# A change to a kernel

A Trainium2 kernel in raw Bass for eight cores. Each change is traced through the code before it is run; then its result is given, and at the end why.

## The inputs

From the reference program:

~~~python
D_MODEL = 1024
BATCH = 1
SEQ = 16384
DEPTH = 1
DEC_BATCH = 2
DEC_SEQ = 8192
PAST_LEN = 128
N_GROUPS = 3
WINDOWS = (128, 512, 2048)
DILATIONS = (1, 4, 16)
HEADS_PER_GROUP = 8
HEAD_DIM = 64
ATTN_WIDTH = HEADS_PER_GROUP * HEAD_DIM
QKV_WIDTH = N_GROUPS * ATTN_WIDTH
CONV_WIDTH = 512
CONV_K = 3
N_BRANCH = 2
IN_WIDTH = 3 * QKV_WIDTH + ATTN_WIDTH + 4 * CONV_WIDTH + N_BRANCH * D_MODEL
RMS_EPS = 1e-6
NEG_BIG = -1e30
kernel_name = "hybrid_dilated_attn_shortconv_encoder"
def setup_inputs(seed: int = 0) -> dict:
    key = jax.random.key(seed)
    ks = jax.random.split(key, 10)
    f32 = jnp.float32
    x_prompt = jax.random.normal(ks[0], (BATCH, SEQ, D_MODEL), f32)
    x_sample = jax.random.normal(ks[1], (DEC_BATCH, DEC_SEQ, D_MODEL), f32)
    norm_g = 1.0 + 0.02 * jax.random.normal(ks[2], (DEPTH, D_MODEL), f32)
    w_in = jax.random.normal(ks[3], (DEPTH, D_MODEL, IN_WIDTH), f32) * D_MODEL ** -0.5
    b_gate = 0.01 * jax.random.normal(ks[4], (DEPTH, N_BRANCH * D_MODEL), f32)
    conv_w = jax.random.normal(ks[5], (DEPTH, CONV_K, CONV_WIDTH), f32) * CONV_K ** -0.5
    w_attn_out = jax.random.normal(ks[6], (DEPTH, ATTN_WIDTH, D_MODEL), f32) * ATTN_WIDTH ** -0.5
    w_conv_out = jax.random.normal(ks[7], (DEPTH, CONV_WIDTH, D_MODEL), f32) * CONV_WIDTH ** -0.5
    w_o = jax.random.normal(ks[8], (DEPTH, D_MODEL, D_MODEL), f32) * D_MODEL ** -0.5
    final_g = 1.0 + 0.02 * jax.random.normal(ks[9], (D_MODEL,), f32)
    return {"x_prompt": x_prompt, "x_sample": x_sample, "norm_g": norm_g, "w_in": w_in,
            "b_gate": b_gate, "conv_w": conv_w, "w_attn_out": w_attn_out,
            "w_conv_out": w_conv_out, "w_o": w_o, "final_g": final_g}
~~~

## The kernel

This version passes the check below. Parts that the changes do not touch are left out, as marked.

~~~python
import contextlib
import heapq
import numpy as np
import ml_dtypes
import concourse.bass as bass
import concourse.mybir as mybir
from concourse.bass_utils import run_bass_kernel_spmd
F32 = mybir.dt.float32
BF16 = mybir.dt.bfloat16
AF = mybir.ActivationFunctionType
ALU = mybir.AluOpType
NCORES = 8
D = 1024
INW = 9216
TOK_CORE = 4096
NHALF = 2
NOWN = 2048
WIN = 4096
XROWS = 6144
EPS = 1e-6
DIL = (1, 4, 16)
VB_T = 192
C_Q, C_K, C_V, C_ZA, C_HC, C_GB, C_GC, C_ZB, C_G = 0, 1536, 3072, 4608, 5120, 5632, 6144, 6656, 7168
CF_HB, CF_CW, CF_FL, CF_BG, CF_MH, CF_EPS = 0, 16, 28, 32, 48, 49
R16 = [4 * (p % 4) + p // 4 for p in range(16)]
SLOT = ({0: 0, 1: 1, 2: 2, 3: 3}, {2: 2, 3: 3, 4: 0, 5: 1})
def _slopes():
    n = 24
    s = 2.0 ** (-8.0 * np.arange(1, n + 1) / n)
    return s.astype(np.float32).reshape(3, 8)
def _tile_off(g):
    idx = np.arange(128)
    if g == 0:
        return 16 * (4 * (idx // 64) + idx % 4) + np.array(R16)[idx % 64 // 4]
    if g == 1:
        return 4 * (16 * (idx // 64) + idx % 16) + idx % 64 // 16
    return idx
def _etab():
    sl = _slopes()
    out = np.zeros((24, 128, 256), np.float32)
    for g in range(3):
        off = _tile_off(g).astype(np.int64)
        for t, base in enumerate((-64, 64)):
            delta = (off[:, None] + base) - off[None, :]
            ad = np.abs(delta)
# ... lines 46 to 51 left out
def _patterns():
    p = np.zeros((128, 6, 64), np.float32)
    for g in range(3):
        lower = _tile_off(g) < 64
        p[:, g, :] = lower[:, None]
        p[:, 3 + g, :] = (~lower)[:, None]
    return p.astype(ml_dtypes.bfloat16).reshape(128, 6 * 64)
class Ref:
    __slots__ = ("a", "cells", "n")
    def __init__(self, a, cells, n):
        self.a = a
        self.cells = cells
        self.n = n
class Buf:
    def __init__(self, space, cell, byte0, ap2d, isz):
        self.space, self.cell, self.byte0, self.isz = space, cell, byte0, isz
        self.t, self.off, self.ps = ap2d.tensor, ap2d.offset, ap2d.ap[0][0]
        self.w = ap2d.ap[1][1]
        self.memo = {}
# ... lines 71 to 87 left out
    def cols(self, c0, n, p0=0, npart=128):
        return self.ap(c0, [[1, n]], p0, npart)
# ... lines 90 to 92 left out
LAT = {"pe": 0.25, "act": 0.12, "dve": 0.12, "pool": 0.6}
class Recorder:
    def __init__(self):
        self.ops = []
        self.lastw = {}
        self.readers = {}
        self.tag = ""
# ... lines 100 to 143 left out
        def offer(o):
            for n in o.engs:
                cand[n].append(o)
# ... lines 147 to 242 left out
def build_program():
    nc = bass.Bass("TRN2", target_bir_lowering=False)
    R = Recorder()
    xw = nc.dram_tensor("xw", [XROWS, D], F32, kind="ExternalInput")
    wblk = nc.dram_tensor("wblk", [88 * 128, 1024], F32, kind="ExternalInput")
    gvec = nc.dram_tensor("gvec", [D], F32, kind="ExternalInput")
    fgvec = nc.dram_tensor("fgvec", [D], F32, kind="ExternalInput")
    cfp_d = nc.dram_tensor("cfp", [128, 32], F32, kind="ExternalInput")
    cbf_d = nc.dram_tensor("cbf", [128, 512], BF16, kind="ExternalInput")
    et_d = nc.dram_tensor("etab", [4 * 128, 1536], BF16, kind="ExternalInput")
    y_d = nc.dram_tensor("y", [TOK_CORE, D], F32, kind="ExternalOutput")
    ck_d = nc.dram_tensor("ck", [12 * 128, 2048], BF16)
    cv_d = nc.dram_tensor("cv", [12 * 128, 16 * VB_T], BF16)
    NSP, NPOOL = 48, 24
    with contextlib.ExitStack() as es:
        def sb(name, shape, dt):
            return es.enter_context(nc.sbuf_tensor(name, shape, dt))
        YB = 119 * 1024
        hnT_t = sb("hnT", [128, 8 * WIN], BF16)
# ... lines 262 to 270 left out
        ps_t = es.enter_context(nc.psum_tensor("ps", [128, 4096], F32))
        sem = {n: es.enter_context(nc.semaphore("s_" + n)) for n in ("pe", "act", "dve", "pool", "rt")}
        for i in range(NSP):
            sem["d_sp%d" % i] = es.enter_context(nc.semaphore("d_sp%d" % i))
        for i in range(NPOOL):
            sem["d_pool%d" % i] = es.enter_context(nc.semaphore("d_pool%d" % i))
        hnT = Buf("hnT", 128, 0, hnT_t[:], 2)
# ... lines 278 to 286 left out
        def yb(kb, nbytes, dt):
            lo = int(kb * 1024)
            assert lo % 32 == 0 and lo + nbytes <= YB, (kb, nbytes)
            a = Y_t[:, lo // 2:(lo + nbytes) // 2]
            if dt == F32:
                a = a.bitcast(F32)
            return Buf("Y", 128, lo, a, 4 if dt == F32 else 2)
# ... lines 294 to 334 left out
        def c_act(n):
            return 0.17 + n * 0.00084
        def c_dve(n):
            return 0.16 + n * 0.00107
        def c_dve2(n):
            return 0.15 + n * 0.00053
        def act(out, in_, func, scale=1.0, bias=None, accum=None):
            kw = {}
            rd, wr = [in_], [out]
            if bias is not None:
                kw["bias"] = bias.a
                rd.append(bias)
            if accum is not None:
                kw["accum_out"] = accum.a
                wr.append(accum)
            R.add("act", [lambda e: e.activation(out=out.a, in_=in_.a, func=func, scale=scale, **kw)],
                  c_act(in_.n) + (0.2 if accum is not None else 0), rd, wr)
        def tt(out, a, b, op, fast=False, eng="dve"):
            R.add(eng, [lambda e: e.tensor_tensor(out=out.a, in0=a.a, in1=b.a, op=op)],
                  c_dve2(out.n) if fast else c_dve(out.n), [a, b], [out])
        def stt(out, a, scalar, b, op0, op1, eng="dve"):
            rd = [a, b]
            sc = scalar
            if isinstance(scalar, Ref):
                rd.append(scalar)
                sc = scalar.a
            R.add(eng, [lambda e: e.scalar_tensor_tensor(out=out.a, in0=a.a, scalar=sc, in1=b.a, op0=op0, op1=op1)],
                  c_dve(out.n), rd, [out])
        def ts(eng, out, a, s1, s2, op0, op1=None, cost=None):
            rd = [a]
            sc1 = s1
            if isinstance(s1, Ref):
                rd.append(s1)
                sc1 = s1.a
            kw = {"op1": op1} if op1 is not None else {}
            R.add(eng, [lambda e: e.tensor_scalar(out=out.a, in0=a.a, scalar1=sc1, scalar2=s2, op0=op0, **kw)],
                  cost if cost is not None else c_dve(out.n), rd, [out])
        def copy(out, in_, engs=("act", "dve"), dcost=None):
            if isinstance(engs, str):
                engs = (engs,)
            costs = tuple(c_act(in_.n) if n == "act" else (dcost or c_dve(in_.n)) for n in engs)
            o = R.add(engs, None, costs, [in_], [out])
            def fn(e):
                if o.eng == "act":
                    return e.activation(out=out.a, in_=in_.a, func=AF.Copy)
                return e.tensor_copy(out=out.a, in_=in_.a)
            o.fns = [fn]
        def mm_cost(n, k):
            return max(n, 64) / 2400.0 + 0.0023
        def pe(mms, writes):
            rd = {}
            for m in mms:
                rd[id(m[1])] = m[1]
                rd[id(m[2])] = m[2]
            fns = [(lambda e, m=m: e.matmul(m[0].a, lhsT=m[1].a, rhs=m[2].a, start=m[3], stop=m[4])) for m in mms]
            R.add("pe", fns, sum(mm_cost(m[2].n, m[5]) for m in mms), list(rd.values()), writes)
# ... lines 391 to 399 left out
                def giving(e, fn=fns[give]):
                    fence["n"] += 1
                    return fn(e).then_inc(sem["rt"], 1)
                def taking(e, fn=fns[take]):
                    return fn(e)._wait_ge(sem["rt"], fence["n"])
# ... lines 405 to 407 left out
        def transposes(pairs, writes):
            rd = {id(i): i for _, i in pairs}
            fns = [(lambda e, o=o, i=i: e.transpose(out=o.a, in_=i.a, identity=ident.a)) for o, i in pairs]
            R.add("pe", fns, 0.0575 * len(pairs), list(rd.values()) + [ident], writes)
        def dma(q, out, in_, reads, writes, us, kind="d"):
            return R.add(q, [lambda e: e.dma_start(out=out, in_=in_)], 0.45 if q == "sp" else 0.6, reads, writes, (kind, us))
        def dma_tr(out, in_, us):
            R.add("sp", [lambda e: e.dma_start_transpose(out=out.a, in_=in_.a)], 1.3, [in_], [out], ("t", us))
        def dram_ref(name, i):
            return Ref(None, frozenset([(name, i)]), 0)
# ... lines 418 to 430 left out
        def own0(h):
            return 64 + 128 * h
        def own_rhs(h, kt, c):
            b = kt * WIN + 1024 * c
            if h == 0:
                return hnT.ap(b + 64, [[256, 4], [1, 128]])
            return hnT.ap(b + 192, [[256, 4], [-192, 2], [1, 64]])
        UNITS = [(0, 0), (0, 1), (0, 2)] + [(hp, g) for hp in (1, 2, 3) for g in (2, 1, 0)]
        FIRST_CONV = (1, 0)
        def unit_group(h, u):
            return 24 * h + u + (h == 0 and u > 0)
        def conv_group(h, ct):
            return 1 if (h, ct) == (0, 0) else 24 * h + 12 + ct
        seq = [None] * 48
        for h in range(NHALF):
            for u, (hp, g) in enumerate(UNITS):
                grp = [c + g * 512 + hp * 128 for c in (C_Q, C_K, C_V)]
                if u % 3 == 1 and hp > 0:
# ... lines 449 to 457 left out
        PLACE = {2: (1, 0, 3)}
        def wload(k, js=range(4), after=(), behind=None):
            if k >= len(seq):
                return
            assert wst["i"] - 1 <= k <= wst["i"]
            wst["i"] = k + 1
            for j in js:
                if j >= len(seq[k]):
                    continue
                col = seq[k][j]
                s = wslot(k, j)
                src = bass.AP(wblk, (col // 128) * 128 * 1024, [[1024, 128], [1, 1024]])
                o = wbf.cols(s * 1024, 1024)
                d = dma("pool", o.a, src, list(after), [o], 1.7)
                if behind is not None:
                    d.deps.add(behind.i)
        def wslot(k, j):
            assert wst["i"] > k
            return 4 * (k % 2) + PLACE.get(k, range(4))[j]
        def w_lhsT(s, kt):
            return wbf.cols(s * 1024 + kt * 128, 128)
        ring = {"r": tuple(range(8)), "i": 0, "at": dict.fromkeys(range(8), 0)}
        def use_bank(b):
            ring["i"] += 1
            ring["at"][b] = ring["i"]
            return b
        def next_bank(among=None):
            return use_bank(min(among or ring["r"], key=lambda b: (ring["at"][b], b)))
        def proj(bk, s, parts):
            mms = []
            for rhs, out in parts:
                for kt in range(8):
                    mms.append((out, w_lhsT(s, kt), rhs(kt), kt == 0, kt == 7, 128))
            pe(mms, [bankv[bk].cols(0, 512)])
        def proj_own(bk, s, h, c, by_block=False):
            if by_block:
                for j in range(4):
                    proj(bk, s, [(lambda kt: hnT.cols(kt * WIN + (4 * c + j) * 256 + 64, 128),
                                  bankv[bk].cols(128 * j, 128))])
                return
            proj(bk, s, [(lambda kt: own_rhs(h, kt, c), bankv[bk].cols(0, 512))])
        R_stat = {"i": 0}
        def stat_pair(np_=128):
            c0 = 2 * (R_stat["i"] % 16)
            R_stat["i"] += 1
            return stat.cols(c0, 1, 0, np_), stat.cols(c0 + 1, 1, 0, np_)
        def root(ms, rs, np_=128):
            mh = cf.cols(CF_MH, 1, 0, np_)
            R.add("pool", [lambda e: e.tensor_tensor(out=rs.a, in0=ms.a, in1=mh.a, op=ALU.pow)], 0.65, [ms, mh], [rs])
            return rs
        def rms_stat(src, junk, np_=128):
            ms, rs = stat_pair(np_)
            act(junk, src, AF.Square, scale=1.0 / 32, accum=ms)
            ts("pool", ms, ms, EPS, None, ALU.add, cost=0.25)
            return root(ms, rs, np_)
        lnc = {}
        def oldest(bufs):
            b = min(bufs, key=lambda b: lnc.get(b, 0))
            lnc[b] = 1 + max(lnc.values(), default=0)
            return b
        def ln_tile(loads, dsts, xts, xns, gb, junk, bank, after=(), kind="late"):
            xt, xn = oldest(xts), oldest(xns)
            x_all, n_all = xt.cols(0, 1024), xn.cols(0, 1024)
            parts = [dram_ref("part%d" % xt.byte0, k) for k in range(len(loads))]
            for k, (row0, dims, p0, np_) in enumerate(loads):
                o = xt.cols(0, 1024, p0, np_)
                d = dma("sp", o.a, bass.AP(xw, row0 * D, [[st * D, n] for st, n in dims] + [[1, D]]), list(after),
# ... lines 525 to 531 left out
            if kind == "d" and bank is None:
                for half, (b, eng) in enumerate(((2, "dve"), (3, "dve"))):
                    c0 = 512 * half
                    pb = bankb[b]
# ... lines 536 to 550 left out
        def load_vec(v, buf):
            o = buf.cols(0, 1024)
            dma("sp", o.a, bass.AP(v, 0, [[0, 128], [1, D]]), [], [o], 1.7)
        def ln_own(p, bank):
            return ln_tile([(16 * 64 + R16[p], [(16, 128)], 0, 128)], [(p * 256 + 64, [[1, 128]], 0, [[1, 128]])],
                    xt0e, xn0, gb0, jk0, bank, kind="d")
        def ln_span(c, i0s, n, bank):
            loads = [(16 * i0 + c, [(16, n), (4, 4)], 4 * n * k, 4 * n) for k, i0 in enumerate(i0s)]
            dsts = [(1024 * c + i0, [[256, 4], [1, n]], 4 * n * k, [[1, 4], [4, n]]) for k, i0 in enumerate(i0s)]
            ln_tile(loads, dsts, xt0, xn0, gb0, jk0, bank)
        def ln_beside():
# ... lines 562 to 574 left out
        def ln_h1(seg, pp, after):
            p = 2 * pp
            to = [(hnT, (p + j) * 256 + SLOT[1][4] * 64, WIN) if seg == 4 else (segV, 64 * (p + j), 1024) for j in range(2)]
            ln_tile([(1024 * seg + R16[p], [(16, 64)], 0, 64), (1024 * seg + R16[p + 1], [(16, 64)], 64, 64)],
                    [to[j] + (64 * j, 64) for j in range(2)], xt1, xn1, gb1, jk1, None, after)
        def seg_in(c):
            copy(hnT.ap(1024 * c + SLOT[1][5] * 64, [[WIN, 8], [256, 4], [1, 64]]),
                 segV.ap(256 * c, [[1024, 8], [64, 4], [1, 64]]), "dve", dcost=1.4)
        NFIRST = (1, 4, 16)
        NKT = (17, 20, 32)
        def tile_dims(g, first, isz):
            if g == 0:
                return 0 if first else 16, [[isz, 1]]
            if g == 1:
                return 0 if first else 4, [[5 * isz, 4]]
            return 0 if first else 16, [[isz, 16]]
# ... lines 591 to 604 left out
        def pieces(h, g, hp, par, k, by_block=(), vt=vtV):
# ... lines 606 to 610 left out
            def setup():
                nf = NFIRST[g]
                ones = {0: [[VB_T // 2, 17 - h]], 1: [[5 * VB_T // 2, 4], [VB_T // 2, 5 - h]],
                        2: [[VB_T // 2, 32 - 16 * h]]}[g]
                t0 = {0: h, 1: h, 2: 16 * h}[g]
                o = vbF[par].ap(t0 * VB_T // 2 + 32, ones + [[1, 32]])
                R.add("pool", [lambda e: e.memset(o.a, 1.0019378662109375)], 0.3 + 0.001 * o.n, [], [o])
                m0, mdims = tile_dims(g, h == 0, VB_T)
                copy(vb_b.ap(m0 * VB_T + 64, mdims + [[1, 64]]), patt.ap((g if h == 0 else 3 + g) * 64, [[0, nf], [1, 64]]),
                     "dve", dcost=0.2 + 0.00027 * 64 * nf)
                if h == 1:
                    carry(1, g, hp, par)
            def piece(s, parts, evac):
                def f():
                    bk = next_bank()
                    proj(bk, s, parts(bankv[bk]))
                    copy(*evac(bankv[bk]))
                return f
            def own(s, c, dst, src):
                def f():
                    bk = next_bank()
                    proj_own(bk, s, h, c, c in by_block)
                    copy(dst, bankv[bk].ap(*src))
                return f
            def tr(t0s, cols):
                def f():
                    bk = next_bank()
                    pb = bankb[bk]
                    n = len(t0s)
                    transposes([(pb.cols(j * 128, 128), vt.cols(c, 128)) for j, c in enumerate(cols)],
                               [pb.cols(0, 1024)])
                    st = t0s[1] - t0s[0] if n > 1 else 1
                    copy(vb_b.ap(t0s[0] * VB_T, [[VB_T * st, n], [128, 2], [1, 64]]),
                         pb.ap(0, [[128, n], [64, 2], [1, 64]]))
                return f
            def tr_dma(t0, n, st, col):
                def f():
                    for hh in range(2):
                        dma_tr(vb_b.ap(t0 * VB_T + 128 * hh, [[VB_T * st, n], [1, 64]]),
                               vt.cols(col, 128 * n, 64 * hh, 64), 0.11 * n)
                return f
            I4 = (0, [[128, 4], [4, 32], [1, 4]])
            FLAT = (0, [[1, 512]])
            if g == 2:
                def keys(half_, c):
                    (pos, n), = runs(h, o0 - 64 + 128 * half_, 128)
                    return piece(sk, lambda bv: [(lambda kt: hnT.ap(kt * WIN + 1024 * c + pos, [[256, 4], [1, 128]]),
                                                  bv.cols(0, 512))],
                                 lambda bv: (kt_b.cols(half_ * 2048 + c * 512, 512), bv.cols(0, 512)))
                def vals(half_, c):
                    def f():
                        bk = next_bank()
                        bv = bankv[bk]
                        mms = []
                        (pos, n), = runs(h, o0 - 64 + 128 * half_, 128)
                        for j in range(4):
                            for kt in range(8):
                                mms.append((bv.cols(j * 128, 128), hnT.cols(kt * WIN + (4 * c + j) * 256 + pos, 128),
                                            w_lhsT(sv, kt), kt == 0, kt == 7, 128))
                        pe(mms, [bv.cols(0, 512)])
                        copy(vb_b.ap((half_ * 16 + 4 * c) * VB_T, [[VB_T, 4], [128, 2], [1, 64]]),
                             bv.ap(0, [[128, 4], [64, 2], [1, 64]]))
# ... lines 673 to 677 left out
            elif g == 1:
                def q_piece(c):
                    def parts(bv):
                        return [(lambda kt, pos=pos, n=n: hnT.ap(kt * WIN + 1024 * c + pos, [[16, n // 16], [256, 4], [1, 16]]),
                                 bv.cols(256 * j, n * 4)) for j, (pos, n) in enumerate(runs(h, o0, 128))]
                    return piece(sq, parts, lambda bv: (qtV[par].cols(c * 512, 512), bv.cols(0, 512)))
                if h == 0:
                    def own1(s, c, buf):
                        return piece(s, lambda bv: [(lambda kt: hnT.ap(kt * WIN + 1024 * c + 64, [[16, 8], [256, 4], [1, 16]]),
                                                     bv.cols(0, 512))],
                                     lambda bv: (buf.cols(640 * c + 64, 512), bv.cols(0, 512)))
                    def edge1(s, buf):
                        return piece(s, lambda bv: [(lambda kt, side=side: hnT.ap(kt * WIN + 48 + 144 * side, [[256, 16], [1, 16]]),
                                                     bv.cols(256 * side, 256)) for side in range(2)],
                                     lambda bv: (buf.ap(0, [[576, 2], [640, 4], [1, 64]]), bv.ap(0, [[256, 2], [64, 4], [1, 64]])))
# ... lines 693 to 699 left out
                    def step1(s, x, buf, col, dims):
                        def parts(bv):
                            out = []
                            for ih in range(2):
                                (pos, _), = runs(h, o0 - 16 + 32 * x + 16 * ih, 16)
                                out.append((lambda kt, pos=pos: hnT.ap(kt * WIN + pos, [[256, 16], [1, 16]]),
                                            bv.ap(64 * ih, [[128, 4], [1, 64]])))
                            return out
                        return piece(s, parts, lambda bv: (buf.ap(col, dims), bv.ap(0, [[128, 4], [1, 128]])))
# ... lines 709 to 714 left out
                def keys0(s, c, buf):
                    def parts(bv):
                        out, off = [], 0
                        for pos, n in runs(h, o0 + 4, 128):
                            out.append((lambda kt, pos=pos, n=n: hnT.ap(kt * WIN + 1024 * c + pos, [[256, 4], [1, n]]),
                                        bv.cols(0, 512) if n == 128 else bv.ap(off, [[128, 4], [1, n]])))
                            off += n
                        return out
                    return piece(s, parts, lambda bv: (buf.ap(128 + 16 * c, [[4, 4], [64, 32], [1, 4]]), bv.ap(*I4)))
                def edge0(s, buf):
                    return piece(s, lambda bv: [(lambda kt: hnT.ap(kt * WIN + o0 - 4, [[256, 16], [132, 2], [1, 4]]),
                                                 bv.cols(0, 128))],
                                 lambda bv: (buf.ap(0, [[4, 16], [33 * 64, 2], [1, 4]]), bv.ap(0, [[8, 16], [4, 2], [1, 4]])))
                def own0_(s, c, buf):
                    return (own(s, c, buf.ap(64 + 16 * c, [[4, 4], [64, 32], [1, 4]]), I4) if h == 0 else keys0(s, c, buf))
                def q0(c):
                    return own(sq, c, qtV[par].ap(16 * c, [[4, 4], [64, 32], [1, 4]]), I4)
# ... lines 732 to 746 left out
            def keep():
                if h == 0:
                    carry(0, g, hp, par)
            rest.append(keep)
            return setup, by_chunk, rest
        def flat(h, u, k):
            hp, g = UNITS[u]
            s, bc, rest = pieces(h, g, hp, u % 2, k)
            return [s] + [p for c in bc for p in c] + rest
        prc = {"i": 0}
        def group(g, par, es_, c, first):
            def tiles(x):
                if g == 0:
                    n = 4 * c + x
                    return n, n, n + 1
                if g == 1:
                    return 4 * c + x, 5 * c + x, 5 * c + x + 1
                return 4 * c + x, 4 * c + x, 16 + 4 * c + x
# ... lines 765 to 767 left out
            def scores():
                mms = []
                for x in range(4):
                    q, lo, hi = tiles(x)
                    for t, kt_ in enumerate((lo, hi)):
                        for hh in range(2):
                            mms.append((bankv[2 + 2 * hh + x // 2].cols((x % 2) * 256 + t * 128, 128),
                                        ktV[par].cols(kt_ * 128, 128, 64 * hh, 64),
                                        qtV[par].cols(q * 128, 128, 64 * hh, 64), True, True, 64))
                return mms
            def probs():
                for hh in range(2):
                    p = pr.cols(hh * 1024, 1024)
                    act(p, bank2[2 + 2 * hh].cols(0, 1024), AF.Exp, scale=0.125)
                    p4 = pr.ap(hh * 1024, [[256, 4], [1, 256]])
                    tt(p4, p4, etv.ap(es_ * 1536 + (g * 2 + hh) * 256, [[0, 4], [1, 256]]), ALU.mult, fast=True)
# ... lines 784 to 816 left out
        def step(grp):
            prev, pend[0] = pend[0], grp
            sc = (grp or prev)[0]()
            if prev is not None:
                prev[4].extend(next_bank((0, 1, 6, 7)) for _ in range(2))
            if prev is None:
                tiled(sc, (2, 3, 4, 5))
# ... lines 824 to 830 left out
        def fin_gate(h, sza, cc, th):
            bk = next_bank()
            bv = bankv[bk].cols(0, 512)
            proj_own(bk, sza, h, cc)
            act(th, bv, AF.Tanh, scale=0.5)
            stt(th, th, 1.0, bv, ALU.add, ALU.mult)
# ... lines 837 to 849 left out
        def fin_both(h, hp, sza, cc):
            th = thV[cc % 2].cols(0, 512)
            fin_gate(h, sza, cc, th)
            fin_rest(hp, cc, th)
        def load_et(i, after=()):
            o = etv.cols((i % 2) * 1536, 1536)
            dma("sp", o.a, bass.AP(et_d, (i % 4) * 128 * 1536, [[1536, 128], [1, 1536]]), list(after), [o], 1.25)
        def masks(h):
            if h == 0:
                ts("dve", patt.cols(0, 192), cbf.cols(0, 192), cf.cols(CF_FL, 1), 1.0, ALU.mult, ALU.add)
            else:
                ts("dve", patt.cols(192, 192), cbf.cols(192, 192), cf.cols(CF_FL + 3, 1), 1.0, ALU.mult, ALU.add)
        def attention(h, more=()):
            fin = []
            for u in range(12):
                hp, g = UNITS[u]
                gi = u % 3
                R.tag = "att%d.%d" % (h, u)
                if gi == 1:
                    if h * 4 + hp + 1 < 8:
                        load_et(h * 4 + hp + 1, [hnT.cols(15 * 256 + 64, 128)] if h + hp == 0 else ())
                k2 = unit_group(h, u + 2)
                if u < 11:
                    wload(k2)
                    nxt = flat(h, u + 1, unit_group(h, u + 1))
                else:
                    nxt = [lambda cc=cc: conv_chunk(h, FIRST_CONV[h], cc) for cc in range(4)]
                per = (len(nxt) + 3) // 4
                for c in range(4):
                    if u == 11 and c == 1:
                        wload(k2, (0, 1, 2))
                    if u == 11 and c == 3:
                        for cc in range(4):
                            fin_gate(h, wslot(unit_group(h, 11), 3), cc, thL[cc].cols(0, 512))
                    step(group(g, u % 2, (h * 4 + hp) % 2, c, gi == 0))
                    if (u, c) in more:
                        more[u, c]()
                    if gi == 0 and fin:
                        fin.pop(0)()
                    for _ in range(per):
                        if nxt:
                            nxt.pop(0)()
                while nxt:
                    nxt.pop(0)()
                if gi == 2 and u < 11:
                    fin = [(lambda cc=cc, hp=hp, k=k2: fin_both(h, hp, wslot(k, 3), cc)) for cc in range(4)]
            wload(k2, (3,))
            step(None)
        cvc = {"i": 0}
        def conv_chunk(h, ct, cc, buf=conv_buf[0], by_block=False):
            CH = [[128, 4], [1, 128]]
# ... lines 901 to 903 left out
            hcs, thb = hcs_[k].cols(0, 512), thb_[k].cols(0, 512)
            bs = [next_bank() for _ in range(4)]
            for b_, j in zip(bs, (0, 1, 3, 2)):
                proj_own(b_, wslot(conv_group(h, ct), j), h, cc, by_block)
            b_hc, b_gc, b_zb, b_gb = (bankv[b_].cols(0, 512) for b_ in bs)
            act(hcs, b_hc, AF.Copy)
            tt(u_.ap(4 * cc * 130 + 1, [[130, 4], [1, 128]]), bankv[bs[1]].ap(0, CH),
               hcs_[k].ap(0, CH), ALU.mult)
            act(thb, b_zb, AF.Tanh, scale=0.5)
            stt(thb, thb, 1.0, b_zb, ALU.add, ALU.mult)
            tt(gz.cols(cc * 512, 512), b_gb, thb, ALU.mult)
        def conv_end(h, ct, buf=conv_buf[0]):
            u_, gz, hcs_, _, ca = buf
            cw = [cf.cols(CF_CW + ct * 3 + k, 1) for k in range(3)]
            beside = u_.ap(129, [[15 * 130 - 129, 2]])
            if h == 0:
                k = cvc["i"] % 2
                cvc["i"] += 1
                b1, b2 = next_bank(), next_bank()
                s_hc, s_gc = (wslot(conv_group(h, ct), j) for j in range(2))
                edge = lambda kt: ex.cols(3 * kt, 3)
                proj(b1, s_hc, [(edge, bankv[b1].cols(0, 3))])
                proj(b2, s_gc, [(edge, bankv[b2].cols(0, 3))])
                hcs = hcs_[k].cols(0, 3)
                act(hcs, bankv[b1].cols(0, 3), AF.Copy)
                tt(beside, bankv[b2].cols(0, 2), hcs_[k].cols(0, 2), ALU.mult)
                tt(ue.cols(2 * ct, 1), bankv[b2].cols(2, 1), hcs_[k].cols(2, 1), ALU.mult)
                copy(ue.cols(2 * ct + 1, 1), u_.cols(15 * 130 + 128, 1), "dve", dcost=0.2)
            else:
                copy(beside, ue.cols(2 * ct, 2), "dve", dcost=0.2)
            U = lambda r0, nr, c0: u_.ap(r0 * 130 + c0, [[130, nr], [1, 128]])
            A = lambda r0, nr: ca.ap(r0 * 128, [[128, nr], [1, 128]])
            ts("dve", A(0, 16), U(0, 16, 1), cw[1], None, ALU.mult, cost=1.29)
            for dst, src, n, c0, w in ((4, 0, 12, 1, 0), (1, 12, 3, 1, 0), (0, 15, 1, 0, 0),
                                       (0, 4, 12, 1, 2), (12, 1, 3, 1, 2), (15, 0, 1, 2, 2)):
                stt(A(dst, n), U(src, n, c0), cw[w], A(dst, n), ALU.mult, ALU.add)
            stt(gconv.cols(ct * NOWN, NOWN), ca.cols(0, NOWN), 0.5, gz.cols(0, NOWN), ALU.mult, ALU.mult)
        def conv(h):
            w = FIRST_CONV[h]
            ring["r"] = tuple(range(8))
            for ct in range(w, 4):
                R.tag = "conv%d.%d" % (h, ct)
                if ct > w:
                    wload(conv_group(h, ct) + 1)
                    for cc in range(4):
                        conv_chunk(h, ct, cc)
                        if ct - w in (1, 2) and cc % 2:
                            i = 2 * (ct - w - 1) + cc // 2
                            fin_rest(3, i, thL[i].cols(0, 512))
                conv_end(h, ct)
        mgc = {"i": 0}
        def merge(h):
            base = 24 * h + 16
            ring["r"] = tuple(range(8))
            for dt_ in range(8):
                R.tag = "merge%d.%d" % (h, dt_)
                s_ga, s_gc, s_o = (wslot(base + dt_, j) for j in range(3))
                wload(base + dt_ + 1)
                if h == 0 and dt_ == 0:
                    load_vec(gvec, gb1)
                if h == 0 and dt_ < 5:
                    for t in range((0, 4, 7, 10, 13)[dt_], (4, 7, 10, 13, 16)[dt_]):
                        ln_h1(4 + t % 2, t // 2, [mergedV.cols(3 * 4096 + (dt_ - 1) * 512, 512)] if dt_ else ())
                if h == 0 and dt_ == 5:
                    load_vec(fgvec, fgV[0])
                if dt_ in (5, 6):
                    for j in range(4):
                        d_ = 4 * (dt_ - 5) + j
                        o = woV.cols(d_ * 1024, 1024)
                        dma("pool", o.a, bass.AP(wblk, (80 + d_) * 128 * 1024, [[1024, 128], [1, 1024]]), [], [o], 1.7)
                for cc in range(4):
                    k = mgc["i"] % 2
                    mgc["i"] += 1
                    tga, tgc = tgaV[k].cols(0, 512), tgcV[k].cols(0, 512)
                    bs = [next_bank() for _ in range(4)]
                    proj_own(bs[0], s_ga, h, cc)
                    proj_own(bs[1], s_gc, h, cc)
                    for j, gv in enumerate((gattn, gconv)):
                        o = bankv[bs[2 + j]].cols(0, 512)
                        pe([(o, wbf.cols(s_o * 1024 + (4 * j + ct) * 128, 128), gv.cols(ct * NOWN + cc * 512, 512),
                             ct == 0, ct == 3, 128) for ct in range(4)], [o])
                    b_a, b_c, o_a, o_c = (bankv[b_].cols(0, 512) for b_ in bs)
                    act(tga, b_a, AF.Tanh, scale=0.5, bias=cf.cols(CF_HB + dt_, 1))
                    act(tgc, b_c, AF.Tanh, scale=0.5, bias=cf.cols(CF_HB + 8 + dt_, 1))
                    stt(tga, tga, 1.0, o_a, ALU.add, ALU.mult)
                    stt(tgc, tgc, 1.0, o_c, ALU.add, ALU.mult)
                    tt(mergedV.cols(cc * 4096 + dt_ * 512, 512), tga, tgc, ALU.add)
        def sqrt_recip(ms, rs, bias):
            R.add("act", [lambda e: e.activation(out=ms.a, in_=ms.a, func=AF.Sqrt, bias=bias.a)], 0.3, [ms, bias], [ms])
            R.add("dve", [lambda e: e.reciprocal(out=rs.a, in_=ms.a)], 0.1, [ms], [rs])
            return rs
        eps = cf.cols(CF_EPS, 1)
        def out_load(h, p):
            xb = xt3[h][p % len(xt3[h])]
            row0 = 16 * own0(h) + R16[p]
            xt = xb.cols(0, 1024)
            dma("sp", xt.a, bass.AP(xw, row0 * D, [[16 * D, 128], [1, D]]), [], [xt], 1.7)
            return xb, row0
        def out_product(o, p, c0, n):
            pe([(o, mergedV.cols((p // 4) * 4096 + d_ * 512 + (p % 4) * 128, 128), woV.cols(d_ * 1024 + c0, n),
                 d_ == 0, d_ == 7, 128) for d_ in range(8)], [o])
        def out_tile(h, p, b0):
            xb, row0 = out_load(h, p)
            xt = xb.cols(0, 1024)
            for nh in range(2):
                out_product(bankv[b0 + nh].cols(0, 512), p, 512 * nh, 512)
            stt(xt, bank2[b0].cols(0, 1024), 0.5, xt, ALU.mult, ALU.add)
            ms, rs = stat_pair()
            act(jk3.cols(0, 1024), xt, AF.Square, scale=1.0 / 32, accum=ms)
            sqrt_recip(ms, rs, eps)
            def scaled():
                stt(xt, xt, rs, fgV[h].cols(0, 1024), ALU.mult, ALU.mult)
                dma("sp" if h else "pool", bass.AP(y_d, (row0 - 1024) * D, [[16 * D, 128], [1, D]]), xt.a, [xt],
                    [dram_ref("y", row0)], 1.7)
            return scaled
        def out_last(p, banks, waiting):
            xb, row0 = out_load(1, p)
            part = []
            for (c0, n), b in zip(((0, 512), (512, 256), (768, 256)), banks):
                o, xh = bankv[b].cols(0, n), xb.cols(c0, n)
                out_product(o, p, c0, n)
                ms, rs = stat_pair()
                stt(xh, o, 0.5, xh, ALU.mult, ALU.add)
                act(jk3.cols(0, n), xh, AF.Square, scale=1.0 / 32, accum=ms)
                part.append((ms, rs))
                if c0 == 0:
                    waiting[0]()
            (m0, r0), (m1, _), (m2, rs) = part
            R.add("dve", [lambda e: e.tensor_scalar(out=r0.a, in0=m0.a, scalar1=m1.a, scalar2=EPS, op0=ALU.add,
                                                    op1=ALU.add)], 0.1, [m0, m1], [r0])
            waiting[1]()
            sqrt_recip(m2, rs, r0)
            for nh in range(2):
                xh = xb.cols(512 * nh, 512)
                stt(xh, xh, rs, fgV[1].cols(512 * nh, 512), ALU.mult, ALU.mult)
                dma("sp", bass.AP(y_d, (row0 - 1024) * D + 512 * nh, [[16 * D, 128], [1, 512]]), xh.a, [xh],
                    [dram_ref("y", row0 + nh * TOK_CORE)], 0.9)
        R.tag = "start"
        ring["r"] = (0, 1, 4, 5, 6, 7)
        grow, one = yb(96, 4096, F32), yb(100, 512, F32)
        g_in, ones = grow.cols(0, 1024, 0, 1), one.cols(0, 128, 0, 1)
        idle = yb(100.5, 1024, BF16)
        R.add("dve", [lambda e: e.memset(ones.a, 1.0)], 0.1, [], [ones])
        R.add("dve", [lambda e: e.memset(idle.cols(0, 512).a, 0.0)], 0.2, [], [idle.cols(0, 512)])
        def warm(n, after=()):
            o, w, x = bankv[5].cols(0, 512), idle.cols(0, 128), idle.cols(0, 512)
            R.add("pe", [lambda e: e.matmul(o.a, lhsT=w.a, rhs=x.a, start=True, stop=True)] * n, 0.43 * n,
                  [w, x] + list(after), [o])
        bcount = {"i": 0}
        def ln_bank():
            bcount["i"] += 1
            return 2 + bcount["i"] % 2
        wload(0, (2, 1))
        R.add("dve", [lambda e: e.memset(cf.cols(CF_MH, 1).a, -0.5)], 0.1, [], [cf.cols(CF_MH, 1)])
        R.add("dve", [lambda e: e.memset(cf.cols(CF_EPS, 1).a, EPS)], 0.1, [], [cf.cols(CF_EPS, 1)])
        dma("sp", g_in.a, bass.AP(gvec, 0, [[D, 1], [1, D]]), [], [g_in], 0.1)
        dma("sp", ident.a, bass.AP(cbf_d, 384, [[512, 128], [1, 128]]), [], [ident], 0.1)
        f_in, pat_in = cf.cols(CF_CW, 32), cbf.cols(0, 384)
        dma("pool", f_in.a, cfp_d.ap(), [], [f_in], 0.2)
        dma("pool", pat_in.a, bass.AP(cbf_d, 0, [[512, 128], [1, 384]]), [], [pat_in], 0.3)
        warm(4)
        for j in range(2):
            b = bankv[6 + j].cols(0, 512)
            pe([(b, ones, grow.cols(512 * j, 512, 0, 1), True, True, 128)], [b])
            copy(gb0.cols(512 * j, 512), b, "act")
        for _ in range(13):
            warm(2)
        xload = [ln_own(0, None)]
        wload(0, (0,), behind=xload[0])
        for p in (1, 2, 3):
            xload.append(ln_own(p, None))
            wload(1, ((0, 1, 3)[p - 1],), behind=xload[p])
        setup, chunks, rest = pieces(0, 0, 0, 0, 0, by_block=(0, 1))
        for c in range(4):
            R.tag = "start%d" % c
            ring["r"] = (0, 1, 4, 6, 7) if c == 0 else (0, 1, 4, 5, 6, 7)
            for f in chunks[c]:
                f()
            if c == 0:
                for p in (0, 0, 0, 1, 1):
                    warm(2, [hnT.cols(7 * WIN + p * 256 + 64, 128)])
            for j in range(4):
                if c < 3:
                    xload.append(ln_own(4 * c + 4 + j, ln_bank()))
                    if c == 0 and j == 0:
                        wload(1, (2,), behind=xload[4])
                else:
                    ln_span(j, (48, 192), 16, ln_bank())
            conv_chunk(0, 0, c, conv_buf[1], c < 2)
            if c == 0:
                for f in (lambda: ts("dve", cf.cols(CF_HB, 16), cf.cols(CF_BG, 16), 0.5, None, ALU.mult, cost=0.2),
                          lambda: masks(0), lambda: masks(1)):
                    f()
                    R.ops[-1].deps.add(xload[4].i)
                setup()
        R.tag = "start4"
        ln_beside()
        load_et(0, [hnT.cols(15 * 256 + 64, 128)])
        conv_end(0, 0, conv_buf[1])
        for f in rest:
            f()
        wload(2, after=[hnT.cols(12 * 256 + 64, 128)])
        def halo(c):
            def f():
                for i0s, n in (((0,), 32), ((32, 208), 16), ((224,), 32)):
                    ln_span(c, i0s, n, next_bank())
            return f
        late = []
        for h in range(NHALF):
            ring["r"] = (0, 1, 6, 7)
            attention(h, {uc: halo(c) for c, uc in enumerate(((0, 2), (0, 3), (1, 0), (1, 1)))} if h == 0 else ())
            conv(h)
            merge(h)
            R.tag = "out%d" % h
            if h == 0:
                ring["r"] = (0, 1, 4, 5)
                wload(24 + 1)
                s0, _, nxt = pieces(1, 0, 0, 0, 24, vt=vtV2)
                for c in range(4):
                    seg_in(c)
                nxt = nxt[:4] + nxt[6:14] + nxt[4:6] + nxt[14:]
                for p in range(16):
                    R.tag = "out%d.%d" % (h, p)
                    late.append(out_tile(h, p, (2, 6)[p % 2]))
                    if p:
                        late.pop(0)()
                    if p == 12:
                        s0()
                    if p >= 4:
                        nxt.pop(0)()
                late.pop(0)()
                while nxt:
                    nxt.pop(0)()
            else:
                load_vec(fgvec, fgV[1])
                for p in range(15):
                    late.append(out_tile(h, p, 2 * (p % 4)))
                    if 0 < p < 14:
                        late.pop(0)()
                out_last(15, (6, 7, 0), late)
        R.tag = ""
        order = R.schedule(400)
        count, dcount, sp_knows = R.assign(order, NSP, NPOOL)
        engs = ("pe", "act", "dve", "pool")
        sp_tail = [o for o in order if o.eng == "sp"][-3:]
        tail_names = [o.token[0] for o in sp_tail]
        needed = {n: set() for n in engs}
        for o in order:
            for s, v in o.waits:
                if s in needed:
                    needed[s].add(v)
        for n in engs:
            needed[n].add(count[n])
        rank = {n: {c: i + 1 for i, c in enumerate(sorted(v))} for n, v in needed.items()}
        with nc.Block() as block:
            def make(kind):
                def body(e):
                    for o in order:
                        if o.eng != kind:
                            continue
                        if o is sp_tail[0]:
                            for s, v in dcount.items():
                                if s not in tail_names and sp_knows.get(s, 0) < v:
                                    e.wait_ge(sem[s], v)
                        w = [(sem[s], rank[s][v] if s in rank else v) for s, v in o.waits]
                        emb = w.pop() if w and o.dma is None else None
                        for sh, v in w:
                            e.wait_ge(sh, v)
                        for j, fn in enumerate(o.fns):
                            ins = fn(e)
                            if j == 0 and emb is not None:
                                ins._wait_ge(emb[0], emb[1])
                        o.ins = ins
                        if o.dma is not None:
                            ins.then_inc(sem[o.token[0]], 16)
                        elif o.token[1] in rank[kind]:
                            ins.then_inc(sem[kind], 1)
                    if kind == "sp":
                        for s in tail_names:
                            e.wait_ge(sem[s], dcount[s])
                        for n in engs:
                            if sp_knows.get(n, 0) < count[n]:
                                e.wait_ge(sem[n], rank[n][count[n]])
                return body
            for kind, name in (("sp", "sync"), ("act", "scalar"), ("dve", "vector"), ("pe", "tensor"), ("pool", "gpsimd")):
                getattr(block, name)(make(kind))
    build_program.order = order
    return nc
_CACHE = {}
def _core_layout():
    lay = []
    for c in range(4):
        lay.append((0, 4096 * c, 16384))
    for b in range(2):
        for c in range(2):
            lay.append((1 + b, 4096 * c, 8192))
    return lay
def kernel(x_prompt, x_sample, norm_g, w_in, b_gate, conv_w, w_attn_out, w_conv_out, w_o, final_g):
    x_prompt = np.asarray(x_prompt, np.float32)
    x_sample = np.asarray(x_sample, np.float32)
    seqs = [x_prompt[0], x_sample[0], x_sample[1]]
    lay = _core_layout()
    if "nc" not in _CACHE:
        _CACHE["nc"] = build_program()
        _CACHE["etab"] = _etab()
        _CACHE["pat"] = _patterns()
        _CACHE["idn"] = np.eye(128, dtype=np.float32).astype(ml_dtypes.bfloat16)
    nc = _CACHE["nc"]
    w1 = np.asarray(w_in, np.float32)[0].reshape(8, 128, 72, 128).transpose(2, 1, 0, 3).reshape(72 * 128, 1024)
    w2 = np.stack([np.asarray(w_attn_out, np.float32)[0], np.asarray(w_conv_out, np.float32)[0]])
    w2 = w2.reshape(2, 4, 128, 8, 128).transpose(3, 2, 0, 1, 4).reshape(8 * 128, 1024)
    w3 = np.asarray(w_o, np.float32)[0]
    wblk = np.ascontiguousarray(np.concatenate([w1, w2, w3], axis=0))
    gvec = np.ascontiguousarray(np.asarray(norm_g, np.float32)[0])
    fgvec = np.ascontiguousarray(np.asarray(final_g, np.float32))
    bg = np.asarray(b_gate, np.float32)[0].reshape(16, 128).T
    cw = np.asarray(conv_w, np.float32)[0].reshape(3, 4, 128).transpose(2, 1, 0).reshape(128, 12)
    cbf = np.ascontiguousarray(np.concatenate([_CACHE["pat"], _CACHE["idn"]], axis=1))
    in_maps = []
    for (sid, t0, S) in lay:
        xs = seqs[sid]
        xwin = np.zeros((XROWS, D), np.float32)
        lo, hi = t0 - 1024, t0 + 5120
        a, b = max(lo, 0), min(hi, S)
        xwin[a - lo:b - lo] = xs[a:b]
        flags = np.zeros((128, 4), np.float32)
        if t0 == 0:
            flags[:, 0] = -1.0
        if t0 + 4096 == S:
            flags[:, 3] = -1.0
        cfp = np.ascontiguousarray(np.concatenate([cw, flags, bg], axis=1).astype(np.float32))
        in_maps.append({"xw": xwin, "wblk": wblk, "gvec": gvec, "fgvec": fgvec, "cfp": cfp, "cbf": cbf,
                        "etab": _CACHE["etab"]})
    res = run_bass_kernel_spmd(nc, in_maps, core_ids=list(range(NCORES)))
    ys = [np.asarray(r["y"], np.float32) for r in res.results]
    y_prompt = np.concatenate(ys[0:4], axis=0)[None]
    y_sample = np.stack([np.concatenate(ys[4:6], axis=0), np.concatenate(ys[6:8], axis=0)], axis=0)
    return (y_prompt, y_sample)
~~~

## The check

Each version is built for the chip and then run in the instruction-level simulator with its race detector on. The run must end, and the outputs must be finite and agree with the reference within bounds. A version can fail by a data race, a semaphore race, a deadlock, NaN or inf, wrong values, a read of memory that it has not written, or a refusal by the build. The simulator fills memory that was never written with NaN and refuses most reads of bytes that still belong to an earlier tile. The race detector takes semaphore waits and drains, with what follows from them, as order. Queue order serves between TensorE's matmuls and transposes, except in the row-tile case below; on another engine it does not order a compute instruction's write after an earlier compute instruction's read, whatever the distance. It also counts as data races, when nothing orders them, two engines on one PSUM bank and 32-partition quadrant, reads included; two matmuls from different row tiles of one tiling mode into one bank and quadrant; and two Pool instructions in which different Q7 cores both read or both write the same 16 partitions, the cores being counted from each operand's start partition. A wait on an engine's compute instruction covers its earlier compute instructions. Most reads of SBUF or PSUM bytes last written under another tensor's name are refused, padding included.

## Change 1, to the kernel above

~~~diff
--- before.py
+++ after.py
@@ -1103,15 +1103,17 @@
         for f in rest:
             f()
         wload(2, after=[hnT.cols(12 * 256 + 64, 128)])
-        def halo(c):
+        def halo(*cs):
             def f():
-                for i0s, n in (((0,), 32), ((32, 208), 16), ((224,), 32)):
-                    ln_span(c, i0s, n, next_bank())
+                for c in cs:
+                    for i0s, n in (((0,), 32), ((32, 208), 16), ((224,), 32)):
+                        ln_span(c, i0s, n, next_bank())
             return f
+        halos = {(0, 3): halo(0), (1, 0): halo(1), (1, 1): halo(2), (1, 2): halo(3)}
         late = []
         for h in range(NHALF):
             ring["r"] = (0, 1, 6, 7)
-            attention(h, {uc: halo(c) for c, uc in enumerate(((0, 2), (0, 3), (1, 0), (1, 1)))} if h == 0 else ())
+            attention(h, halos if h == 0 else ())
             conv(h)
             merge(h)
             R.tag = "out%d" % h
~~~

### Trace

1. The diff, line by line.
   - `def halo(*cs)`: the closure loops over several chunks. Each chunk runs `ln_span(c, i0s, n, next_bank())` three times, touching `xt0`, `xn0`, `gb0`, `jk0`, the stat pairs, one ring bank and `hnT`.
   - `halos`: chunk 0 moves from (0,2) to (0,3), chunk 1 from (0,3) to (1,0), chunk 2 from (1,0) to (1,1), chunk 3 from (1,1) to (1,2).
   - `attention(h, halos if h == 0 else ())`: same type of argument, and nothing for h=1.

2. Python binding. Does any closure see the wrong c? In `halo(0)`, `cs` is (0,), and the inner `for c in cs` runs immediately inside `f`. `ln_span` builds `loads` and `dsts` at the call. `cs` is private to each closure, so the four closures write chunks 0, 1, 2 and 3. All four keys satisfy `(u, c) in more` exactly once, so 12 `ln_span` calls remain.

3. Bytes written. For chunk c the destinations are `1024 * c + i0` with steps of 256: positions 0..31, then 32..47 and 208..223, then 224..255. Positions 48..63 and 192..207 come from the start section, `ln_span(j, (48, 192), 16, ...)`, and 64..191 come from `ln_own`. The three calls complete 0..255 for blocks 4c..4c+3.

4. First readers by unit. During u=0 the pieces of unit 1 (g=1) are recorded. `own1` reads 64..191. `edge1` reads `48 + 144*side` over 16, so 48..63 and 192..207. Neither touches halo positions. Unit 0 (g=0) has `edge0` reading 60..63 and 192..195, also outside. Part of the g=1 piece list is left out; the printed span functions for h=0 cover the edge width of 16. Delaying chunk 0 within u=0 therefore starves no printed reader.

5. Unit 2 (g=2) is recorded during u=1 and does read the halo. `keys(half_, c)` takes window position `o0 - 64 + 128*half_`, 0 or 128, over 128 positions; `vals` does the same for blocks 4c+j. Its reads span 0..255 of chunk c only. Is each chunk normalised before it is read? The loop order is `step`, `more[u, c]()`, then `per` pops.

6. The g=2 chunk lists are left out. With one q, two keys and two vals per chunk, the flat list is setup, 20 chunk pieces and at least `keep`: 22 entries, per = 25//4 = 6.
   - (1,0): halo 0 came at (0,3), halo 1 just ran. Pops: setup, the four q pieces and one key piece of chunk 0.
   - (1,1): halo 2 runs first. Pops: three of chunk 0 and three of chunk 1.
   - (1,2): halo 3 runs first. Pops: one of chunk 1, four of chunk 2 and one of chunk 3.
   - (1,3): the rest, with everything written.

   Even one or two more entries per quarter keep the keys and vals of (1,0) within chunk 1. Producers precede readers on this count.

7. Storage reused under the LN buffers. Could something between old (1,1) and new (1,2) overwrite `gb0`? Placement in Y is left out. New writes in that interval are chunk 1 of unit 2: `kt_b` 512..1023 and 2560..3071, `vb_b` tiles 4..7 and 20..23, `qtV[0]`. The setup memset already touched all 32 tiles of `vb_b` at (1,0), before the old chunk 3, so an overlap there would have been met before. The q region had been filled for unit 0. `fin_both` first runs at u=3, with u=2 between. Only the upper key columns remain unproved, and nothing printed puts `gb0` on them.

8. PSUM and ordering. `next_bank()` draws from ring (0, 1, 6, 7) as earlier; the banks chosen shift. `step` allocates and uses its two banks when called, before `more`, and scores use 2..5. The Trainium skill's PSUM page makes simultaneous engine access to one bank and quadrant an error; the recorder receives `bankv`/`bankb` references for each access. Its `add` and `assign` are left out, but the move adds no new kind of access.

9. Row tiles. The transposes in LN use full partitions, while score matmuls on rows 0..63 and 64..127 stay in banks 2, 3 and 4, 5. No new row-tile pair meets in one bank. No weight slot moves, so `wload` asserts see the same sequence.

10. Weighing. The riskiest access is `keys(1, 2)` or `vals(_, 2)`, first recorded in (1,2), and chunk 3 late in (1,2). It closes on `more[u, c]()` standing before `nxt.pop(0)()`. The residual doubt is the unseen Y placement and chunk lists. The forecast is that the version passes.

Verdict before the run: it passes the check (chance of passing: 90 in 100).

### Result

The version passed the check.

## Why change 1 passed

A near version read memory that it had not written, or went out of bounds:

~~~text
RuntimeError: Attempt to read data for sbuf tensor hnT (id: 6) accessed memory that's partially uninitialized
~~~

From that version to this one:

~~~diff
--- before.py
+++ after.py
@@ -1104,13 +1104,15 @@
             f()
         wload(2, after=[hnT.cols(12 * 256 + 64, 128)])
-        def halo(c):
+        def halo(*cs):
             def f():
-                for i0s, n in (((0,), 32), ((32, 208), 16), ((224,), 32)):
-                    ln_span(c, i0s, n, next_bank())
+                for c in cs:
+                    for i0s, n in (((0,), 32), ((32, 208), 16), ((224,), 32)):
+                        ln_span(c, i0s, n, next_bank())
             return f
+        halos = {(0, 3): halo(0), (1, 0): halo(1), (1, 1): halo(2), (1, 2): halo(3)}
         late = []
         for h in range(NHALF):
             ring["r"] = (0, 1, 6, 7)
-            attention(h, {uc: halo(c) for c, uc in enumerate(((0, 3), (1, 0), (1, 0), (1, 1)))} if h == 0 else ())
+            attention(h, halos if h == 0 else ())
             conv(h)
             merge(h)
~~~

Unit 2 (g=2) is the first reader of the halo columns. For h=0 its `keys` and `vals` cover window positions 0..255 of each chunk, and all four chunks must be complete. The rule comes from the code and the message: every `hnT` column needs a recorded write before its read.

In `attention`, `more[u, c]()` stands before the `nxt.pop(0)()` calls. The passing version has four distinct keys, `{(0, 3): halo(0), (1, 0): halo(1), (1, 1): halo(2), (1, 2): halo(3)}`, so chunk 1 is produced at (1,0), chunk 2 at (1,1) and chunk 3 at (1,2). Each is in time for its pops if unit 2's left-out piece list runs chunk by chunk.

The near version zipped `enumerate` with `((0, 3), (1, 0), (1, 0), (1, 1))` in a dict comprehension. The key (1,0) occurs twice and the later value wins, so `halo(1)` was discarded and `halo(2)` ran there. Chunk 1 then kept only positions 48..207 of its blocks, written by `ln_own` and the start `ln_span`; 0..47 and 208..255 stayed unwritten. Unit 2's chunk 1 reads span both kinds, which fits "partially uninitialized" on `hnT`. The message does not name the reader, so `keys` or `vals` of unit 2 is likely.

On a chip. No chip run of this version is shown, and a pass in the simulator leaves that open.

The trace in hindsight. The forecast was right. Step 2 decided it (four keys, each met once, 12 `ln_span` calls), with steps 5 and 6 for order. Step 7 is false in one place: "New writes in that interval are chunk 1 of unit 2". By step 6's own count of 22 entries and six pops, (1,1) takes three pieces of chunk 0 and three of chunk 1, so chunk 0 writes also fall before `halo(3)`. Step 6 rested on an assumed chunk list; step 7 on the unseen placement in Y; step 8 on the left-out `add` and `assign`. The pass settles those doubts for the simulator: no halo came too late and no overlap spoiled `gb0`. No second fault was named.

To carry over. When callbacks are scheduled through a dict built from a tuple of slots, check that the keys are distinct, since a repeated key silently drops a producer; then check that each remaining producer is recorded before its first reader.
